# A change to a kernel

A Trainium2 kernel in raw Bass. Each change is traced through the code before it is run; then its result is given, and at the end why.

## The inputs

From the reference program:

~~~python
D_MODEL = 2048
BATCH = 1
SEQ = 256
DEPTH = 2
HEAD_DIM = 128
A_HEADS = 6
A_HALF = HEAD_DIM // 2
A_WIDTH = A_HEADS * HEAD_DIM
B_HEADS = 6
B_WIDTH = B_HEADS * HEAD_DIM
B_Q_RANK = 512
B_KV_RANK = 256
IDX_HEADS = 16
IDX_DIM = 64
TOPK_MAX = 256
C_GROUPS = 4
C_GROUP_DIM = 128
C_WIDTH = C_GROUPS * C_GROUP_DIM
CHUNK = 128
MIX_WIDTH = A_WIDTH + B_WIDTH + C_WIDTH
IN_SIZES = (A_WIDTH, A_WIDTH, A_WIDTH, B_Q_RANK, B_KV_RANK, IDX_DIM, IDX_HEADS, C_WIDTH, C_WIDTH)
IN_COLS = sum(IN_SIZES)
MEM_LEN = 256
X_HEADS = 4
X_DIM = 128
FFN_HIDDEN = ((-(-8 * D_MODEL // 3) + 255) // 256) * 256
REL_BUCKETS = 32
REL_MAX_DIST = 128
REL_HEADS = A_HEADS + B_HEADS
Q_BLOCK = 128
EPS = 1e-6
DEPTH_2 = 1
HEAD_DIM_2 = 64
N_Q_HEADS = D_MODEL // 128
N_KV_HEADS = 4
Q_PER_KV = N_Q_HEADS // N_KV_HEADS
ATTN_W = N_Q_HEADS * HEAD_DIM_2
KV_W = N_KV_HEADS * HEAD_DIM_2
WINDOW = 128
BLOCK = 128
SSM_W = D_MODEL // 2
GROUP = 16
N_GROUPS = SSM_W // GROUP
STATE = 64
NORM_EPS = 1e-6
def setup_inputs(seed=0):
    out = dict(first_inputs(seed))
    for name, value in second_inputs(seed + 1).items():
        if name != "x":
            out[name + "_2"] = value
    return out
def setup_inputs(seed=0):
    import zlib
    import numpy as np
    out = dict(_drawn_inputs(seed))
    spreads = {}
    factors = {'c_ln_g': 2.932,
     'c_ln_b': 6.368,
     'norm_w_2': 8.0,
     'q_norm_w_2': 8.0,
     'k_norm_w_2': 8.0,
     'sinks_2': 8.0,
     'A_re_2': 64.0,
     'A_im_2': 64.0,
     'log_dt_2': 64.0,
     'B_re_2': 64.0,
     'B_im_2': 64.0,
     'C_re_2': 64.0,
     'C_im_2': 64.0,
     'b_glu_2': 53.093}
    for name, (base, spread) in spreads.items():
        noise = np.random.default_rng([zlib.crc32(name.encode()), seed]).standard_normal(out[name].shape)
        drawn = base * np.exp(spread * noise) if base else spread * noise
        out[name] = __import__('jax').numpy.asarray(drawn.astype(out[name].dtype))
    for name, factor in factors.items():
        out[name] = (out[name] * factor).astype(out[name].dtype)
    return out
~~~

## The kernel

This version passes the check below. Parts that the changes do not touch are left out, as marked.

~~~python
import math
from contextlib import ExitStack
import concourse.bass as bass
import numpy as np
from concourse import mybir
F32 = mybir.dt.float32
F32R = mybir.dt.float32r
ALU = mybir.AluOpType
ACT = mybir.ActivationFunctionType
AX = mybir.AxisListType
P = 128
D = 2048
KD = D // P
T = 256
NT = T // P
# ... lines 16 to 23 left out
KU = 2
W = 512
SLOTS = 4
# ... lines 27 to 30 left out
        self.name, self.kchunks, self.width, self.form = name, kchunks, width, form
        self.unit, self.index = unit, index
        self.ku = KU * W // width if name in PACKED else KU
        self.units = kchunks // self.ku
        self.parity, self.turn = index % 2, index // 2
        self.end = unit + self.units
        self.blocks = width // P
def plan(specs):
    groups, unit = {}, 0
    for n, (name, kchunks, width, form) in enumerate(specs):
        groups[name] = Group(name, kchunks, width, form, unit, n)
# ... lines 42 to 44 left out
NJ = FF // W
START = [(f"mem_{a}{l}", KD, W, form) for l in range(L) for a, form in (("k", "C"), ("v", "T"))]
MG, MU = plan(START)
LAYER = [("cq", KD, W, "T"), ("ckv", KD, 336, "T"), ("qk0", KD, W, "C"), ("qi0", 4, W, "C"), ("uv1", 2, 256, "T"),
# ... lines 49 to 59 left out
LG, LU = plan(LAYER)
# ... lines 61 to 73 left out
SG, SU = plan(SECOND)
# ... lines 75 to 79 left out
    units = [("unit", g, n) for g in groups for n in range(g.units)]
# ... lines 81 to 135 left out
LTP = numbered(LTURNS)
NTP = len(LTP)
NCT = 8
# ... lines 139 to 176 left out
STP = numbered(STURNS + ([] if len(STURNS) % 2 == 0 else ["end"]))
# ... lines 178 to 186 left out
    def __init__(self, layer, turn=None):
        self.layer, self.turn = layer, turn
    def n(self, kind, count):
        per, step, before = COUNTS[kind] if isinstance(kind, str) else (kind, 0, 0)
        if self.layer is None:
            return count
        value = self.layer * per + (before + count)
        return value if self.turn is None or not step else self.turn * step + value
# ... lines 195 to 213 left out
def build(nc, stream, x, mem, x_cols, mem_cols, params, rows, post_g, sparams, sinks, onehot, rel, b_rows, c_pack, out,
          toep_scratch, mem_scratch, turn_scratch, map_scratch, b_scratch, u_scratch):
    ctx = ExitStack()
    with ctx:
        place = [nc.sbuf_base + (-nc.sbuf_base) % 512]
        base = place[0]
        ctx.enter_context(nc.sbuf_tensor("arena", [P, (nc.sbuf_usable_end - base) // 4 - 16], F32))
# ... lines 221 to 228 left out
        hi = [sb(f"hi{s}", [P, KU, W], F32R) for s in range(SLOTS)]
        lo = [sb(f"lo{s}", [P, KU, W], F32R) for s in range(SLOTS)]
        h = sb("h", [P, NT, D])
        x_at = place[0]
        xh = sb("xh", [P, KD, T], F32R)
        xl = sb("xl", [P, KD, T], F32R)
# ... lines 235 to 245 left out
        ident = sb("ident", [P, P])
# ... lines 247 to 266 left out
        cq = sb("cq", [P, NT, W])
# ... lines 268 to 347 left out
        acc = [ctx.enter_context(nc.psum_tensor(f"acc{n}", [P, NT, W], F32)) for n in range(2)]
        tp = [ctx.enter_context(nc.psum_tensor(f"tp{n}", [P, 4, T], F32)) for n in range(2)]
        accC = [a[:, :, :].rearrange("p a (b t) -> p (a b) t", t=T) for a in acc]
        def sem(name):
            return ctx.enter_context(nc.semaphore(name))
        raw_loaded = [sem(f"raw_loaded{s}") for s in range(SLOTS)]
        hi_done = sem("hi_done")
# ... lines 355 to 362 stand in the diff
        acc_read = [sem(f"acc_read{n}") for n in range(2)]
        tp_full = sem("tp_full")
        tp_read = [sem(f"tp_read{n}") for n in range(2)]
        const_ready = sem("const_ready")
# ... lines 367 to 389 left out
        h_quads = sem("h_quads")
# ... lines 391 to 396 left out
        out_roots = sem("out_roots")
        x_hi = sem("x_hi")
        x_pair = sem("x_pair")
        x_half = sem("x_half")
# ... lines 401 to 510 left out
        def take_turn(pe, pos, turn):
            pe.wait_ge(tp_read[turn % 2], pos.n("turn2", turn // 2 + 1))
            return tp[turn % 2]
        def see_turn(eng, pos, turn):
            eng.wait_ge(tp_full, pos.n("turn", turn + 1))
            return tp[turn % 2]
        def after_turn(eng, pos, turn):
            eng.wait_ge(tp_read[turn % 2], pos.n("turn2", turn // 2 + 2))
        def see_group(eng, pos, g):
            eng.wait_ge(unit_used, pos.n("unit", g.end + SLOTS))
            return (accC if g.form == "C" else acc)[g.parity]
        def after_group(eng, pos, g):
            eng.wait_ge(acc_read[g.parity], pos.n("acc", g.turn + 2))
# ... lines 524 to 552 left out
        def _(sp):
# ... lines 554 to 557 left out
            for s in range(SLOTS):
                sp.wait_ge(split_done, s + 1)
                sp.dma_start(flat(raw[s]), stream[s * P:(s + 1) * P, :]).then_inc(raw_loaded[s], 16)
                load_mem(s + 1, max(2, 4 * s), 4 * s + 4)
            with sp.Fori(1, (MU + L * LU + SU) // SLOTS) as i:
                for s in range(SLOTS):
                    sp.wait_ge(split_done, i * SLOTS + (s + 1))
# ... lines 565 to 572 left out
                else:
                    after_group(sp, Pos(L), SG["out3"])
                sp.dma_start(out[t * P:(t + 1) * P, 3 * W:4 * W], h[:, t, 3 * W:4 * W]).then_inc(out_stored, 16)
            sp.wait_ge(out_stored, 80)
# ... lines 577 to 585 stand in the diff
                            also_read()
                    if unit_ready is not None:
                        unit_ready(n)
                    if quad_ready is not None and n % 2 == 0:
                        quad_ready(n // 2)
                    s = (g.unit + n) % SLOTS
                    pe.wait_ge(split_done, pos.n("unit", g.unit + n + 1 + SLOTS))
                    for k in range(g.ku):
                        c = n * g.ku + k
                        if chunk_ready is not None:
                            chunk_ready(c)
                        first, final = c == 0, c == g.kchunks - 1
                        high, low = part_of(hi[s], g, k), part_of(lo[s], g, k)
                        if g.form == "T":
                            for t in range(NT):
                                o = a[:, t, 0:g.width]
                                ah, al = a_h[:, c, t * P:(t + 1) * P], a_l[:, c, t * P:(t + 1) * P]
                                nc.tensor.matmul(o, ah, high, start=first, stop=False)
                                nc.tensor.matmul(o, ah, low, start=False, stop=False)
                                last = nc.tensor.matmul(o, al, high, start=False, stop=final)
                        else:
                            for b in range(g.blocks):
                                o = a[:, b, :]
                                wh, wl = hi[s][:, k, b * P:(b + 1) * P], lo[s][:, k, b * P:(b + 1) * P]
                                nc.tensor.matmul(o, wh, a_h[:, c, :], start=first and b % 2 == 0, stop=False,
                                                 skip_group_check=True)
                                nc.tensor.matmul(o, wh, a_l[:, c, :], start=False, stop=False, skip_group_check=True)
                                last = nc.tensor.matmul(o, wl, a_h[:, c, :], start=False, stop=final,
                                                        skip_group_check=True)
                    last.then_inc(unit_used, 1)
            def first_unit(pos, g, a_h, a_l):
                s = g.unit % SLOTS
                pe.wait_ge(acc_read[g.parity], pos.n("acc", g.turn + 1))
                pe.wait_ge(hi_done, g.unit + 1)
                for c in range(g.ku):
                    for b in range(g.blocks):
                        o, wh = accC[g.parity][:, b, :], hi[s][:, c, b * P:(b + 1) * P]
                        nc.tensor.matmul(o, wh, a_h[:, c, :], start=c == 0 and b % 2 == 0, stop=False,
                                         skip_group_check=True)
                        nc.tensor.matmul(o, wh, a_l[:, c, :], start=False, stop=False, skip_group_check=True)
                pe.wait_ge(split_done, g.unit + 1 + SLOTS)
# ... lines 627 to 630 left out
                last.then_inc(unit_used, 1)
            def last_product(pos, g, a_h, a_l, also_read=None):
# ... lines 633 to 636 left out
                for t in range(NT):
                    for n in range(early, g.units):
                        if n == 0 and t == 0:
                            pe.wait_ge(acc_read[g.parity], pos.n("acc", g.turn + 1))
# ... lines 641 to 643 left out
                        if t == 0:
                            pe.wait_ge(split_done, pos.n("unit", g.unit + n + 1 + SLOTS))
                        for k in range(KU):
                            c = n * KU + k
                            ah, al = a_h[:, c, t * P:(t + 1) * P], a_l[:, c, t * P:(t + 1) * P]
# ... lines 649 to 652 left out
                        if t == NT - 1:
                            last.then_inc(unit_used, 1)
                    if t == 0:
                        last.then_inc(first_tile, 1)
            def tile_product(pos, g, a_h, a_l, tile_ready):
                pe.wait_ge(acc_read[g.parity], pos.n("acc", g.turn + 1))
                for t in range(NT):
                    tile_ready(t)
                    for n in range(g.units):
                        s = (g.unit + n) % SLOTS
                        if t == 0:
                            pe.wait_ge(split_done, pos.n("unit", g.unit + n + 1 + SLOTS))
                        for k in range(KU):
                            c = n * KU + k
                            o = acc[g.parity][:, t, :]
                            ah, al = a_h[:, c, t * P:(t + 1) * P], a_l[:, c, t * P:(t + 1) * P]
# ... lines 669 to 671 left out
                        if t == NT - 1:
                            last.then_inc(unit_used, 1)
            def transposes(pos, turn, blocks, begins=True, ends=True):
# ... lines 675 to 677 left out
                if ends:
                    last.then_inc(tp_full, 1)
            def norm(pos, k, tag, turns):
                def part(q, ts):
                    return [(c, t, y[:, t, (4 * q + c) * P:(4 * q + c + 1) * P]) for t in ts for c in range(4)]
                pe.wait_ge(in_rows, NT * k + 1)
                for q in (0, 1):
                    transposes(pos, turns[f"{tag}{q}"], part(q, (0,)), ends=False)
                pe.wait_ge(in_rows, NT * k + NT)
                for q in (0, 1):
                    transposes(pos, turns[f"{tag}{q}"], part(q, (1,)), begins=False)
                def quad_ready(q):
                    after_turn(pe, pos, turns[f"{tag}{q}"])
                    if q < 2:
                        transposes(pos, turns[f"{tag}{q + 2}"], part(q + 2, range(NT)))
                return quad_ready
# ... lines 694 to 705 stand in the diff
                def quad(q):
                    o = take_turn(pe, pos, turns[f"{tag}{q}"])
                    for t in range(NT):
# ... lines 709 to 750 stand in the diff
                def unit_ready(n):
                    if n % 2 == 0:
                        pe.wait_ge(x_half, pos.n(12, n // 2 + 1))
                    else:
                        after_turn(pe, pos, LTP[f"pre{n // 2}"])
                return unit_ready
# ... lines 757 to 766 left out
            pe.sem_inc(unit_used, SLOTS)
# ... lines 768 to 783 left out
            for n in range(MG["mem_v0"].units):
                product(pos, MG["mem_v0"], xh, xl, only=n)
                if n == 4:
                    pe.wait_ge(mem_spread, 1)
                    for t in range(NT):
                        transposes(pos, MTP[f"rsb{t}"], [(0, 0, rs_wide[:, t, :])])
            for n in range(MG["mem_k1"].units):
                product(pos, MG["mem_k1"], xh, xl, only=n, quad_ready=lambda q: pe.wait_ge(mem_split, q + 1))
# ... lines 792 to 807 stand in the diff
                            product(pos, g, ckh, ckl, only=n)
                    elif step == "rsb":
                        pe.wait_ge(rs_spread, pos.n(1, 1))
                        for t in range(NT):
                            transposes(pos, LTP[f"rsb{t}"], [(0, 0, rs_wide[:, t, :])])
                    elif step == "bq":
                        pe.wait_ge(lat_rows, pos.n(1, 1))
                        transposes(pos, LTP["bq"], [(c, t, cq[:, t, c * P:(c + 1) * P])
# ... lines 816 to 819 left out
                    elif step == "ix":
# ... lines 821 to 830 left out
                        last.then_inc(tp_full, 1)
                    elif step == "bL":
# ... lines 833 to 842 left out
                        last.then_inc(tp_full, 1)
                    elif step == "aL":
# ... lines 845 to 855 left out
                        last.then_inc(tp_full, 1)
# ... lines 857 to 861 left out
                    elif step == "bV":
# ... lines 863 to 872 left out
                        last.then_inc(tp_full, 1)
                    elif step == "aV":
# ... lines 875 to 887 left out
                        last.then_inc(tp_full, 1)
# ... lines 889 to 894 left out
                    elif step == "c":
                        pe.wait_ge(v_rows, pos.n(1, 1))
                        pe.wait_ge(cw_ready, pos.n(1, 1))
                        o = take_turn(pe, pos, LTP["c"])
                        for t in range(NT):
                            for g in range(4):
                                w = PC["c_w"].start + g * P
                                last = nc.tensor.matmul(o[:, g, t * P:(t + 1) * P], cv[:, t, g * P:(g + 1) * P],
# ... lines 903 to 910 stand in the diff
                pe.wait_ge(memkv_loaded, pos.n(32, 32))
                for i in range(NT):
                    o = take_turn(pe, pos, LTP[f"xL{i}"])
                    for hd in range(HX):
# ... lines 915 to 922 left out
                    last.then_inc(tp_full, 1)
                values = acc[LG["xq"].parity]
                for i in range(NT):
# ... lines 926 to 935 left out
                    last.then_inc(tp_full, 1)
                for i in range(NT):
                    for m in range(2):
                        pe.wait_ge(x_copied, pos.n(4, 2 * i + m + 1))
                        for hd in (2 * m, 2 * m + 1):
                            for b in range(NT):
                                last = nc.tensor.matmul(values[:, i, hd * P:(hd + 1) * P], vm[:, b, hd * P:(hd + 1) * P],
# ... lines 943 to 949 stand in the diff
                                                   for c in range(4) for t in range(NT)])
                def down(pos, j):
                    after_turn(pe, pos, LTP[f"h{j}"])
                    for n in range(4):
                        if n == 3 and j == NJ - 2:
                            across(pos, NJ - 1)
                        product(pos, LG[f"down{j}_{n}"], hTh, hTl)
                def hidden(pos, j):
                    product(pos, LG[f"gate{j}"], xh, xl)
# ... lines 959 to 965 stand in the diff
                        hidden(Pos(layer, turn), j)
                for j in (NJ - 2, NJ - 1):
                    hidden(pos, j)
                after_turn(pe, pos, LTP[f"h{NJ - 1}"])
                for n in range(3):
# ... lines 971 to 978 stand in the diff
                transposes(pos, STP[f"rsb{t}"], [(0, 0, rs_wide2[:, t, :])])
            product(pos, SG["kv"], xh, xl)
            for step, *at in SMIX:
                if step == "unit":
                    g, n = at
                    if g is SG["ap0"] and n == 0:
                        pe.wait_ge(ag_split, 2)
                    if g.kchunks == KD:
                        product(pos, g, xh, xl, only=n)
# ... lines 988 to 996 left out
                elif step == "wL":
# ... lines 998 to 1008 left out
                    last.then_inc(tp_full, 1)
# ... lines 1010 to 1014 left out
                elif step == "wV":
# ... lines 1016 to 1026 left out
                    last.then_inc(tp_full, 1)
                elif step == "inputs":
                    c, part = at
# ... lines 1030 to 1035 left out
                    last.then_inc(tp_full, 1)
                elif step == "outputs":
# ... lines 1038 to 1046 left out
                    last.then_inc(tp_full, 1)
# ... lines 1048 to 1069 left out
        class Splitter:
            LEAD = SLOTS - 1
# ... lines 1072 to 1077 left out
            def before(self, pos, g, n, limit):
                while self.next < min(g.unit + n + 1 + self.LEAD, limit):
                    self.split(pos, self.next)
                    self.next += 1
# ... lines 1082 to 1084 left out
        def _(act):
            def split(pos, u):
                s = u % SLOTS
                act.wait_ge(raw_loaded[s], pos.n("raw", 16 * (u // SLOTS + 1)))
                act.wait_ge(unit_used, pos.n("unit", u + 1))
                w = width_of(pos, u)
                nc.scalar.activation(hi[s][:, :, 0:w], raw[s][:, :, 0:w], ACT.Copy).then_inc(hi_done, 1)
# ... lines 1092 to 1110 left out
            def across_high(pos, tag, turns, gain, g):
                for q in range(4):
                    if q >= 2:
                        units.before(pos, g, 2 * q - 4, g.end)
                    o = see_turn(act, pos, turns[f"{tag}{q}"])
                    for c in range(4):
                        last = nc.scalar.activation(xh[:, 4 * q + c, :], o[:, c, :], ACT.Copy, scale=gain(4 * q + c))
                    last.then_inc(x_hi, 1)
            def norm(pos, k, tag, turns, gain, src, g):
# ... lines 1120 to 1134 stand in the diff
                squares_in(pos, h, k)
            def squares_out(pos, branch, groups, added=False):
                for n, g in enumerate(groups):
                    a = acc[g.parity]
                    if n == 3:
                        units.before(pos, g, g.units + (not added) - units.LEAD, LU + SLOTS)
                        act.wait_ge(first_tile, pos.n(3, branch + 1))
                    elif added and n == 2:
                        units.before(pos, g, g.units - 2, LU + SLOTS)
# ... lines 1144 to 1149 left out
                    for t in range(NT):
                        if added and n == 2 and t == 0:
                            hold(act, y_third, pos.n(1, 1), passed)
                        elif added and n == 2:
                            hold(act, acc_read[g.parity], pos.n("acc", g.turn + 2), passed)
                        if added and n == 3:
                            hold(act, y_half, pos.n(2, t + 1), passed)
                        elif not added and n == 3 and t == 1:
                            see_group(act, pos, g)
                        elif not added and n < 3 and t == 1:
                            hold(act, y_taken, pos.n(6, 3 * branch + n + 1), passed)
                        act.drain()
                        last = nc.scalar.activation(junk[:, 0:W], y[:, t, n * W:(n + 1) * W] if added else a[:, t, :],
# ... lines 1163 to 1173 stand in the diff
                for c in range(heads):
                    z = lg[k % 2][:, c, 0:S]
                    last = nc.scalar.activation(z, z, ACT.Exp, bias=nmx[k % 2][:, c:c + 1],
                                                accum_out=sm[k % 2][:, c:c + 1])
# ... lines 1178 to 1186 left out
            for q in range(4):
                if q:
                    units.before(pos, MG["mem_k0"], (-3, -2, -1, 1)[q], MU)
                if q == 3:
                    act.wait_ge(toep_full, 1)
                    nc.scalar.activation(toep[:, :], acc[1][0:12, 0, 0:TOEP], ACT.Copy).then_inc(toep_copied, 1)
                for c in range(4):
# ... lines 1194 to 1199 left out
                    last = nc.scalar.activation(xh[:, 4 * q + c, :], memT[:, 4 * q + c, :], ACT.Copy,
                                                scale=mem_g(0, 4 * q + c))
# ... lines 1202 to 1221 left out
            for q in range(4):
# ... lines 1223 to 1225 left out
                act.wait_ge(unit_used, g.unit + 2 * q + 2 + SLOTS)
# ... lines 1227 to 1229 left out
            def mem_values(l):
# ... lines 1231 to 1234 left out
                for t in range(NT):
                    last = nc.scalar.activation(memkv[:, l, 1, t * W:(t + 1) * W], a[:, t, :], ACT.Copy,
                                                scale=rs[:, t:t + 1])
# ... lines 1238 to 1257 left out
            for q in range(4):
                g = MG["mem_v1"]
                units.before(pos, g, 2 * q + 1, MU + SLOTS)
                act.wait_ge(unit_used, g.unit + 2 * q + 2 + SLOTS)
                for c in range(4 * q, 4 * q + 4):
                    last = nc.scalar.activation(xh[:, c, :], xT[:, c, :], ACT.Copy, scale=pcol("mix_pre_g", c))
                    if c % 2:
                        last.then_inc(x_pair, 1)
# ... lines 1266 to 1272 left out
            for layer in range(L):
# ... lines 1274 to 1282 left out
                for step, *at in MIX:
# ... lines 1284 to 1330 left out
                    elif step == "ix":
# ... lines 1332 to 1337 left out
                        nc.scalar.activation(lg[n % 2][:, :, 0:P * (i + 1)], o[:, :, 0:P * (i + 1)], ACT.Relu,
                                             scale=float(64 ** -0.5)).then_inc(tp_read[LTP[f"ix{i}_{b}"] % 2], 1)
# ... lines 1340 to 1450 left out
                else:
                    act.dma_start(craw[:, :, :, :].rearrange("p m s w -> p (m s w)"), c_pack).then_inc(craw_loaded, 16)
                    for j in range(1, NJ):
# ... lines 1454 to 1459 left out
                        if makes:
                            if c == 0:
                                act.wait_ge(maps_made, 1)
                            for half in range(2):
                                units.before(pos, LG[f"gate{j}"], 2 * half, LU + SLOTS)
                                act.drain()
                                for b in range(2 * half, 2 * half + 2):
                                    n = 4 * c + b
                                    nc.scalar.activation(turn_a[:, b, :], iota[:, :], ACT.Copy, scale=ssm[:, 3, n:n + 1])
                                    last = nc.scalar.activation(turn_b[:, b, :], iota[:, :], ACT.Identity,
                                                                scale=ssm[:, 5, n:n + 1], bias=round_)
# ... lines 1471 to 1549 left out
            for step, *at in SMIX:
# ... lines 1551 to 1624 left out
                elif step == "b_spread":
# ... lines 1626 to 1628 left out
                    for q in range(2):
                        at_ = SC["halves"].start + q
                        last = nc.scalar.activation(wide[:, :, 64 * q:64 * q + 64], b_part[:, :, :], ACT.Copy,
                                                    scale=spar[0:96, at_:at_ + 1])
# ... lines 1633 to 1680 left out
        def _(dve):
            def split(pos, u):
                s = u % SLOTS
                dve.wait_ge(hi_done, pos.n("unit", u + 1))
                w = width_of(pos, u)
                nc.vector.tensor_tensor(lo[s][:, :, 0:w], raw[s][:, :, 0:w], hi[s][:, :, 0:w].bitcast(F32),
                                        ALU.subtract).then_inc(split_done, 1)
            units = Splitter(split)
            def norm(pos, k, tag, turns, gain, src, g, keep=None):
                for t in range(NT):
                    dve.wait_ge(in_roots, pos.n("norm", NT * k + t + 1))
# ... lines 1692 to 1694 left out
                for q in range(4):
                    if q >= 2:
                        units.before(pos, g, 2 * q - 4, g.end)
                    dve.wait_ge(x_hi, pos.n("hi", HIS.get(f"{tag}{q}", q) + 1))
# ... lines 1699 to 1704 left out
                    last.then_inc(tp_read[turns[f"{tag}{q}"] % 2], 1)
            def gains(n):
                return gpost[:, n * W:(n + 1) * W].unsqueeze(1).to_broadcast([P, NT, W])
            def branch_out(pos, k, groups, add=False):
# ... lines 1709 to 1713 left out
                for n, g in enumerate(groups):
# ... lines 1715 to 1726 left out
                    part = y[:, :, n * W:(n + 1) * W]
# ... lines 1728 to 1730 left out
                    if not add and n < 3:
                        nc.vector.tensor_tensor(part[:, 1, :], a[:, 1, :], row_gain, ALU.mult).then_inc(y_taken, 1)
# ... lines 1733 to 1735 left out
                    elif not add:
# ... lines 1737 to 1739 left out
                        dve.wait_ge(out_roots, pos.n(6, 2 * k + 1))
# ... lines 1741 to 1744 left out
                    elif n < 2:
                        nc.vector.tensor_tensor(part, part, a[:, :, :], ALU.add).then_inc(acc_read[g.parity], 1)
                        dve.wait_ge(out_squares, pos.n(15, 5 * k + n + 1))
                        nc.vector.tensor_tensor(part, part, gains(n), ALU.mult)
                    elif n == 2:
                        nc.vector.tensor_tensor(part[:, 0, :], part[:, 0, :], a[:, 0, :], ALU.add).then_inc(y_third, 1)
                        nc.vector.tensor_tensor(part[:, 1, :], part[:, 1, :], a[:, 1, :], ALU.add)\
                          .then_inc(acc_read[g.parity], 1)
                    else:
                        nc.vector.tensor_tensor(part[:, 0, :], part[:, 0, :], a[:, 0, :], ALU.add).then_inc(y_half, 1)
                        first_sums()
                        units.before(pos, g, g.units - units.LEAD, LU + SLOTS)
                        see_group(dve, pos, g)
                        nc.vector.tensor_tensor(part[:, 1, :], part[:, 1, :], a[:, 1, :], ALU.add).then_inc(y_half, 1)
# ... lines 1759 to 1766 stand in the diff
                    nc.vector.scalar_tensor_tensor(h[:, 0, cols], y[:, 0, cols], prs[:, 0:1], h[:, 0, cols],
                                                   ALU.mult, ALU.add).then_inc(h_quads, 1)
            def add_quad(q, add=False):
                cols = slice(q * W, (q + 1) * W)
                if q == 3 and add:
                    nc.vector.tensor_tensor(y[:, :, cols], y[:, :, cols], gains(q), ALU.mult)
                if add:
                    dve.drain()
                for t in range(NT):
# ... lines 1776 to 1788 stand in the diff
                            dve.wait_ge(x_pair, pos.n(24, 8 * k + 2 * q + c // 2 + 1))
                        last = nc.vector.scalar_tensor_tensor(xl[:, 4 * q + c, :], o[:, c, :], gain(4 * q + c),
# ... lines 1791 to 1805 stand in the diff
                nc.vector.tensor_scalar(nmx[k % 2][:, 0:heads], mx[k % 2][:, 0:heads], -scale, None, ALU.mult)\
                  .then_inc(max_ready, 1)
            dve.sem_inc(split_done, SLOTS)
            for n in range(2):
                dve.sem_inc(acc_read[n], 1)
                dve.sem_inc(tp_read[n], 1)
            pos = Pos(None)
            dve.wait_ge(par2_loaded, 16)
            mem_g = lambda l, c: spar[:, SC["mem_g"].start + l * KD + c:SC["mem_g"].start + l * KD + c + 1]
# ... lines 1815 to 1832 left out
            for q in range(4):
# ... lines 1834 to 1842 left out
                if q == 2:
                    for t in range(NT):
                        o = see_turn(dve, pos, MTP[f"rsb{t}"])
                        nc.vector.tensor_copy(rsb[:, t * P:(t + 1) * P], o[:, 0, 0:P])\
                          .then_inc(tp_read[MTP[f"rsb{t}"] % 2], 1)
# ... lines 1848 to 1911 left out
            for layer in range(L):
# ... lines 1913 to 1925 left out
                for step, *at in MIX:
# ... lines 1927 to 1985 left out
                    elif step == "top":
                        i, first, final = at
# ... lines 1988 to 2619 left out
    blocks = {}
# ... lines 2621 to 2624 left out
        blocks[name] = w_in[:, lo_:hi_]
# ... lines 2626 to 2657 left out
    w_in, at, blocks = a["w_in_2"], 0, {}
# ... lines 2659 to 2693 left out
        blocks = layer_blocks(a, l)
        stream += [units_of(blocks[name], g) for name, g in LG.items()]
    second = second_blocks(a)
# ... lines 2697 to 2726 left out
~~~

## The check

Each version is built for the chip and then run in the instruction-level simulator with its race detector on. The run must end, and the outputs must be finite and agree with the reference within bounds. A version can fail by a data race, a semaphore race, a deadlock, NaN or inf, wrong values, a read of memory that it has not written, or a refusal by the build. The simulator fills memory that was never written with NaN and refuses most reads of bytes that still belong to an earlier tile.

## Change 1, to the kernel above

~~~diff
--- before.py
+++ after.py
@@ -355,8 +355,9 @@
         split_done = sem("split_done")
         out_first = sem("out_first")
         h_first = sem("h_first")
-        tp_first = sem("tp_first")
-        x_low_first = sem("x_low_first")
+        tp_early = sem("tp_early")
+        tile_high = sem("tile_high")
+        tile_low = sem("tile_low")
         q_first = sem("q_first")
         q_second = sem("q_second")
         unit_used = sem("unit_used")
@@ -577,9 +578,9 @@
         @block.tensor
         def _(pe):
             def product(pos, g, a_h, a_l, only=None, quad_ready=None, unit_ready=None, also_read=None,
-                        chunk_ready=None):
+                        chunk_ready=None, begin=0):
                 a = (accC if g.form == "C" else acc)[g.parity]
-                for n in range(g.units) if only is None else (only,):
+                for n in range(begin, g.units) if only is None else (only,):
                     if n == 0:
                         pe.wait_ge(acc_read[g.parity], pos.n("acc", g.turn + 1))
                         if also_read is not None:
@@ -694,12 +695,13 @@
             def stay_warm(into, src, n):
                 for _ in range(n):
                     nc.tensor.matmul(acc[into][:, 0, :], src[:, 0, 0:P], src[:, 0:2, :], start=True, stop=True)
-            FILL_IN = {0: (6, 3, 3), 1: (1, 4, 3), 2: (3, 3, 3)}
-            def raw_norm(pos, k, tag, turns, g):
+            FILL_IN = {0: (6, 2), 1: (1, 2), 2: (3, 2)}
+            def raw_start(pos, k, tag, turns, g):
                 src = cqh if k else h2h
-                before, between, behind = FILL_IN[k]
-                def tile(o, q, t):
-                    for c in range(4):
+                before, between = FILL_IN[k]
+                a = (accC if g.form == "C" else acc)[g.parity]
+                def tile(o, q, t, chunks=range(4)):
+                    for c in chunks:
                         last = nc.tensor.transpose(o[:, c, t * P:(t + 1) * P],
                                                    h[:, t, (4 * q + c) * P:(4 * q + c + 1) * P], ident[:, :])
                     return last
@@ -709,42 +711,57 @@
                         pe.wait_ge(h_quads, pos.n(24, 8 * k + 2 * q + t + 1))
                         last = tile(o, q, t)
                     last.then_inc(tp_full, 1)
-                both = [take_turn(pe, pos, turns[f"{tag}{q}"]) for q in (0, 1)]
+                def chunk(c, t):
+                    s, k_ = (g.unit + c // KU) % SLOTS, c % KU
+                    pe.wait_ge(tile_low, pos.n(24, 8 * k - 8 + 4 * t + c + 1))
+                    part = slice(t * P, (t + 1) * P)
+                    ah, al = xh[:, c, part], xl[:, c, part]
+                    if g.form == "T":
+                        o = a[:, t, :]
+                        nc.tensor.matmul(o, ah, hi[s][:, k_, :], start=c == 0, stop=False)
+                        nc.tensor.matmul(o, ah, lo[s][:, k_, :], start=False, stop=False)
+                        return nc.tensor.matmul(o, al, hi[s][:, k_, :], start=False, stop=False)
+                    for b in range(g.blocks):
+                        o = a[:, b, part]
+                        wh, wl = hi[s][:, k_, b * P:(b + 1) * P], lo[s][:, k_, b * P:(b + 1) * P]
+                        nc.tensor.matmul(o, wh, ah, start=c == 0 and t == 0 and b % 2 == 0, stop=False,
+                                         skip_group_check=True)
+                        nc.tensor.matmul(o, wl, ah, start=False, stop=False, skip_group_check=True)
+                        last = nc.tensor.matmul(o, wh, al, start=False, stop=False, skip_group_check=True)
+                    return last
+                first, second = [take_turn(pe, pos, turns[f"{tag}{q}"]) for q in (0, 1)]
                 pe.wait_ge(acc_read[g.parity], pos.n("acc", g.turn + 1))
                 if k:
                     pe.wait_ge(out_squares, pos.n(15, 5 * (k - 1) + 3))
                 stay_warm(g.parity, src, before)
-                for q in (0, 1):
-                    pe.wait_ge(h_quads, pos.n(24, 8 * k + q + 1))
-                    tile(both[q], q, 0)
+                pe.wait_ge(h_quads, pos.n(24, 8 * k + 1))
+                tile(first, 0, 0).then_inc(tp_early, 1)
+                pe.wait_ge(h_quads, pos.n(24, 8 * k + 2))
+                tile(second, 1, 0)
                 stay_warm(g.parity, src, between)
-                pe.wait_ge(h_first, pos.n(3, k))
                 for c in range(4):
-                    if c == 2:
+                    if c % KU == 0:
+                        pe.wait_ge(split_done, pos.n("unit", g.unit + c // KU + 1 + SLOTS))
+                    if c == 3:
+                        pe.wait_ge(h_first, pos.n(3, k))
+                        tile(first, 0, 1, (0, 1)).then_inc(tp_early, 1)
                         pe.wait_ge(h_quads, pos.n(24, 8 * k + 3))
-                    last = nc.tensor.transpose(both[0][:, c, P:2 * P], h[:, 1, c * P:(c + 1) * P], ident[:, :])
-                    if c == 1:
-                        last.then_inc(tp_first, 1)
-                last.then_inc(tp_full, 1)
-                def unit_ready(n):
-                    q = n // 2
-                    if n == 0:
-                        stay_warm(g.parity, src, behind)
-                        pe.wait_ge(x_low_first, pos.n(3, k))
-                    elif n % 2 == 0:
+                        tile(first, 0, 1, (2, 3)).then_inc(tp_full, 1)
+                    chunk(c, 0)
+                pe.wait_ge(h_quads, pos.n(24, 8 * k + 4))
+                tile(second, 1, 1).then_inc(tp_full, 1)
+                for c in range(4):
+                    last = chunk(c, 1)
+                    if c % KU == KU - 1:
+                        last.then_inc(unit_used, 1)
+                def chunk_ready(c):
+                    q = c // 4
+                    if c % 4 == 0:
                         pe.wait_ge(x_half, pos.n(12, 4 * k + q + 1))
-                    else:
-                        if n == 1:
-                            pe.wait_ge(h_quads, pos.n(24, 8 * k + 4))
-                            tile(both[1], 1, 1).then_inc(tp_full, 1)
+                    elif c % 4 == 2:
                         after_turn(pe, pos, turns[f"{tag}{q}"])
-                        if q < 2:
-                            quad(q + 2)
-                return unit_ready
-            def second_chunk(pos, k):
-                def chunk_ready(c):
-                    if c == 1:
-                        pe.wait_ge(x_half, pos.n(12, 4 * k + 1))
+                    elif c % 4 == 3 and q < 3:
+                        quad(q + 1)
                 return chunk_ready
             def given_rows(pos):
                 pe.sem_inc(tp_full, 4)
@@ -792,16 +809,19 @@
             product(pos, MG["mem_v1"], xh, xl)
             for layer in range(L):
                 pos = Pos(layer)
-                ready = raw_norm(pos, 0, "pre", LTP, LG["cq"]) if layer else given_rows(pos)
+                ready = {"chunk_ready": raw_start(pos, 0, "pre", LTP, LG["cq"])} if layer else \
+                    {"unit_ready": given_rows(pos)}
                 for step, *at in MIX:
                     if step == "unit":
                         g, n = at
                         if g is LG["qi0"] and n == 0:
                             after_turn(pe, pos, LTP["bq"])
                             after_turn(pe, pos, LTP["bkv"])
-                        if g.kchunks == KD:
-                            product(pos, g, xh, xl, only=n, unit_ready=ready if g is LG["cq"] else None,
-                                    chunk_ready=second_chunk(pos, 0) if g is LG["cq"] else None)
+                        if g is LG["cq"]:
+                            if layer == 0 or n >= 4 // KU:
+                                product(pos, g, xh, xl, only=n, **ready)
+                        elif g.kchunks == KD:
+                            product(pos, g, xh, xl, only=n)
                         elif g.kchunks == 4:
                             product(pos, g, cqh, cql, only=n)
                         else:
@@ -903,8 +923,8 @@
                                                         par[:, w:w + P], start=True, stop=True)
                         last.then_inc(tp_full, 1)
                 branch_products(pos, 0, "wo", xh, xl, lambda q: pe.wait_ge(mix_split, pos.n(4, q + 1)))
-                ready = raw_norm(pos, 1, "xpre", LTP, LG["xq"])
-                product(pos, LG["xq"], xh, xl, unit_ready=ready, chunk_ready=second_chunk(pos, 1))
+                ready = raw_start(pos, 1, "xpre", LTP, LG["xq"])
+                product(pos, LG["xq"], xh, xl, chunk_ready=ready, begin=4 // KU)
                 free = LG["xo0"]
                 pe.wait_ge(acc_read[free.parity], pos.n("acc", free.turn + 1))
                 stay_warm(free.parity, xl, 3)
@@ -943,7 +963,7 @@
                                                         xz[i][:, hd, b * P:(b + 1) * P], start=b == 0, stop=b == 1)
                     last.then_inc(x_values, 1)
                 branch_products(pos, 1, "xo", cqh, cql)
-                ready = raw_norm(pos, 2, "fpre", LTP, LG["gate0"])
+                ready = raw_start(pos, 2, "fpre", LTP, LG["gate0"])
                 def across(pos, j):
                     pe.wait_ge(gated, pos.n("gated", j + 1))
                     transposes(pos, LTP[f"h{j}"], [(c, t, hm[j % 2][:, t, c * P:(c + 1) * P])
@@ -959,7 +979,7 @@
                     across(pos, j - 1)
                     product(pos, LG[f"up{j}"], xh, xl)
                     down(pos, j - 1)
-                product(pos, LG["gate0"], xh, xl, unit_ready=ready, chunk_ready=second_chunk(pos, 2))
+                product(pos, LG["gate0"], xh, xl, chunk_ready=ready, begin=4 // KU)
                 product(pos, LG["up0"], xh, xl)
                 with pe.Fori(0, (NJ - 1) // 2 - 1) as turn:
                     for j in (1, 2):
@@ -971,8 +991,8 @@
                     product(pos, LG[f"down{NJ - 1}_{n}"], h2h, h2l)
                 last_product(pos, LG[f"down{NJ - 1}_3"], h2h, h2l)
             pos = Pos(L)
-            ready = raw_norm(pos, 0, "norm", STP, SG["q0"])
-            product(pos, SG["q0"], xh, xl, unit_ready=ready, chunk_ready=second_chunk(pos, 0))
+            ready = raw_start(pos, 0, "norm", STP, SG["q0"])
+            product(pos, SG["q0"], xh, xl, chunk_ready=ready, begin=4 // KU)
             product(pos, SG["q1"], xh, xl)
             pe.wait_ge(rs_spread, pos.n(1, 1))
             for t in range(NT):
@@ -1120,15 +1140,20 @@
                 squares_in(pos, src, k)
                 across_high(pos, tag, turns, gain, g)
             def raw_norm(pos, k, tag, turns, gain, g):
-                for q in range(4):
-                    if q:
-                        units.before(pos, g, 2 * q - 2, g.end)
-                    o = tp[turns[f"{tag}{q}"] % 2]
+                o = tp[turns[f"{tag}0"] % 2]
+                for t in range(NT):
+                    part = slice(t * P, (t + 1) * P)
+                    act.wait_ge(tp_early, pos.n(6, 2 * k - 1 + t))
                     for c in range(4):
-                        if q == 0 and c == 0:
-                            act.wait_ge(tp_first, pos.n(3, k))
-                        elif c == (2 if q == 0 else 0):
-                            see_turn(act, pos, turns[f"{tag}{q}"])
+                        if t == 1 and c == 2:
+                            see_turn(act, pos, turns[f"{tag}0"])
+                        nc.scalar.activation(xh[:, c, part], o[:, c, part], ACT.Copy, scale=gain(c)).then_inc(tile_high, 1)
+                    if t == 0:
+                        units.before(pos, g, 0, g.end)
+                for q in range(1, 4):
+                    units.before(pos, g, 2 * q - 2, g.end)
+                    o = see_turn(act, pos, turns[f"{tag}{q}"])
+                    for c in range(4):
                         last = nc.scalar.activation(xh[:, 4 * q + c, :], o[:, c, :], ACT.Copy, scale=gain(4 * q + c))
                         if c % 2:
                             last.then_inc(x_pair, 1)
@@ -1163,11 +1188,12 @@
                                                     ACT.Square, scale=D ** -0.5, accum_out=pss[:, t, n:n + 1])
                         if n == 3:
                             last.then_inc(out_squares, 1)
+                            if t == 0 and added:
+                                units.before(pos, g, g.units + 1 - units.LEAD, LU + SLOTS)
                         elif not added and t == 0:
                             last.then_inc(first_squares, 1)
                     if n < 3:
                         last.then_inc(out_squares, 1)
-                units.before(pos, groups[3], groups[3].units, LU + SLOTS)
             def exps(pos, n, k, heads):
                 S = P * (PAIRS[k][0] + 1)
                 act.wait_ge(max_ready, n)
@@ -1759,8 +1785,6 @@
                         dve.drain().then_inc(acc_read[g.parity], 1)
                         dve.wait_ge(out_roots, pos.n(6, 2 * k + 1))
                         add_first_tile()
-                dve.drain()
-                dve.wait_ge(out_roots, pos.n(6, 2 * k + 2))
             def add_first_tile():
                 for q in (0, 1):
                     cols = slice(q * W, (q + 1) * W)
@@ -1776,13 +1800,30 @@
                     nc.vector.scalar_tensor_tensor(h[:, t, cols], y[:, t, cols], prs[:, t:t + 1], h[:, t, cols],
                                                    ALU.mult, ALU.add).then_inc(h_quads, 1)
             def raw_norm(pos, k, tag, turns, gain, g, add=False):
+                o = tp[turns[f"{tag}0"] % 2]
+                def low(c, t):
+                    part = slice(t * P, (t + 1) * P)
+                    dve.wait_ge(tile_high, pos.n(24, 8 * k - 8 + 4 * t + c + 1))
+                    return nc.vector.scalar_tensor_tensor(xl[:, c, part], o[:, c, part], gain(c),
+                                                          xh[:, c, part].bitcast(F32), ALU.mult, ALU.subtract)
+                for c in range(4):
+                    if c == 2:
+                        units.before(pos, g, -2, g.end)
+                    low(c, 0).then_inc(tile_low, 1)
+                dve.drain()
+                dve.wait_ge(out_roots, pos.n(6, 2 * k))
                 for n in range(2):
                     cols = slice(n * W // 2, (n + 1) * W // 2)
                     nc.vector.scalar_tensor_tensor(h[:, 1, cols], y[:, 1, cols], prs[:, 1:2], h[:, 1, cols],
                                                    ALU.mult, ALU.add).then_inc((h_first, h_quads)[n], 1)
                 nc.vector.scalar_tensor_tensor(h[:, 1, W:2 * W], y[:, 1, W:2 * W], prs[:, 1:2], h[:, 1, W:2 * W],
                                                ALU.mult, ALU.add).then_inc(h_quads, 1)
-                for q in range(4):
+                for c in range(4):
+                    low(c, 1).then_inc(tile_low, 1)
+                dve.drain().then_inc(tp_read[turns[f"{tag}0"] % 2], 1)
+                dve.sem_inc(x_half, 1)
+                units.before(pos, g, -1, g.end)
+                for q in range(1, 4):
                     o = tp[turns[f"{tag}{q}"] % 2]
                     for c in range(4):
                         if c % 2 == 0:
@@ -1791,15 +1832,14 @@
                                                               xh[:, 4 * q + c, :].bitcast(F32), ALU.mult, ALU.subtract)
                         if c == 1:
                             last.then_inc(x_half, 1)
-                        elif q == 0 and c == 0:
-                            last.then_inc(x_low_first, 1)
                     last.then_inc(tp_read[turns[f"{tag}{q}"] % 2], 1)
-                    if q == 0 and add:
+                    units.before(pos, g, q - 1 if q < 3 else 2 * q, g.end)
+                    if q == 1 and add:
                         late = y[:, :, 2 * W:3 * W]
                         nc.vector.tensor_tensor(late, late, gains(2), ALU.mult)
-                    if q < 2:
-                        add_quad(q + 2, add)
-                    units.before(pos, g, 2 * q, g.end)
+                    if q < 3:
+                        add_quad(q + 1, add)
+                        units.before(pos, g, q, g.end)
             def maxima(k, src, heads, S, scale):
                 nc.vector.tensor_reduce(mx[k % 2][:, 0:heads], src, AX.X, ALU.max)
                 dve.drain()
~~~

### Trace

1. The hunks in order.
 - Semaphores: `tp_first` and `x_low_first` go; `tp_early`, `tile_high` and `tile_low` come.
 - `product`: gains `begin=0`, so the unit loop can start late.
 - `raw_norm` on the tensor queue becomes `raw_start`. It transposes quad 0 by row tile into `tp`, multiplies chunks 0..3 per row tile (`chunk`) into `acc[g.parity]`, increments `unit_used` twice, and returns a `chunk_ready`. `second_chunk` goes.
 - Four call sites (cq, xq, gate0, q0): skip units 0 and 1 through `begin=4 // KU` or `n >= 4 // KU`.
 - Scalar `raw_norm`: quad 0 becomes eight half-width activations on `tile_high`; quads 1..3 keep `x_pair`.
 - `squares_out`: the closing `units.before` goes; a smaller one comes after t = 0 when `added`.
 - Vector `branch_out`: the closing drain and `out_roots` wait move into `raw_norm`.
 - Vector `raw_norm`: eight `low` instructions for quad 0 on `tile_low`, one `sem_inc(x_half, 1)`, then quads 1..3. `add_quad` and `units.before` are moved.

2. New counters. The first raw norm is layer 0, k = 1, since layer 0's k = 0 uses `given_rows`. The tensor queue adds 2 to `tp_early`; the waits are `pos.n(6, 2 * k - 1 + t)` = 1 and 2. At k = 2 they are 3 and 4; at layer 1, k = 0, they are 5 and 6. `Pos(2)` gives 11 and 12. `tile_high` and `tile_low` gain 8 per norm against `8 * k - 8 + 4 * t + c + 1`: 1..8 at k = 1, 9..16 at k = 2, 17..24 at layer 1, k = 0. All three close.

3. PSUM banks of `tp`. `[P, 4, T]` fp32 puts c = 0, 1 in the first bank and c = 2, 3 in the second. Does a transpose of row tile 1 meet a reader of row tile 0? The Trainium skill's PSUM page says that two engines in one bank and quadrant collide whatever the columns. Before `tile(first, 0, 1, (0, 1))` the tensor queue has waited for `tile_low` 3, which covers the first bank, and for `h_first`. That semaphore comes from a vector instruction after the drain that follows `low(3, 0)`, so the second bank's readers are done too. ScalarE's c = 0, 1 reads for t = 1 start at the second `tp_early` while `(2, 3)` writes the other bank. ScalarE's c = 2 waits in `see_turn`. No collision.

4. Accumulation bits. Form T starts each `a[:, t, :]` bank at c = 0. Form C starts at c = 0, t = 0, even b, clearing a whole bank shared by blocks b and b + 1. The t = 1 columns then find clear bits and overwrite; b + 1 does the same. `stay_warm` writes bank 0 earlier, and its set bits are cleared by that start. `product` resumes at c = 4 with `first` false. The sums are kept.

5. `unit_used` and splits, with u = `g.unit`. `chunk(1, 1)` and `chunk(3, 1)` add one each, matching the two skipped units. In `squares_out` the non-added path reaches `end + 2` at n = 3; the added path reaches it after t = 0 through `g.units + 1 - units.LEAD`. The high parts of u and u + 1 thus precede the vector queue's `units.before(pos, g, -2, g.end)`. ScalarE's `units.before(pos, g, 0, g.end)` after its first row tile needs units u - 2 and u - 1 used, and both precede `raw_start` on the tensor queue. How `units.next` crosses a layer boundary stands in lines left out; the first raw norm, inside layer 0, does not depend on it.

6. `out_roots`. The old end wait for branch k was `2 * k + 2`; the new one in `raw_norm` with k + 1 is `2 * k`, the same number. Across a layer, `Pos(layer + 1)` with k = 0 gives 6 more than the old layer base, again the same. The producers are not printed, but the count is unchanged.

7. `x_half`. The tensor queue waits for `pos.n(12, 4 * k + q + 1)` at c = 4, 8, 12. At layer 0, k = 1 these are 6, 7, 8. Quad 0's share is now `dve.sem_inc(x_half, 1)`, and quads 1..3 add one each at c = 1. Four per norm is preserved.

8. `x_pair`. Is quad 0's share preserved here as well? Before the change ScalarE ran `for q in range(4)` with `if c % 2: last.then_inc(x_pair, 1)`, giving 8 per norm. After it, quad 0 ends only in `.then_inc(tile_high, 1)`, and the loop holding `x_pair` is `for q in range(1, 4)`, giving 6. The vector wait lies between two hunks and is unchanged: `dve.wait_ge(x_pair, pos.n(24, 8 * k + 2 * q + c // 2 + 1))`. No `sem_inc(x_pair, ...)` is added in either `raw_norm`, although `x_half` received one.

9. Base value of `x_pair`. The mem_v1 block increments it for each odd c over 16 chunks, which gives 8. That is the 8 assumed for layer 0, k = 0. In the old code the first wait at k = 1 (q = 0, c = 0) was for 9, met by the first pair of that norm, so the base is consistent.

10. Run at layer 0, k = 1. ScalarE finishes quad 0 with `x_pair` = 8. It sees quad 1 (`tp_full` from `tile(second, 1, 1)`) and raises `x_pair` to 9 and 10. VectorE finishes `low(3, 1)`, drains, raises `x_half` to 5, and enters q = 1, c = 0. The wait is for 8 + 2 + 0 + 1 = 11.
 To reach 11, ScalarE must finish c = 1 of quad 2, behind `see_turn(act, pos, turns[f"{tag}2"])`. That needs `quad(2)` on the tensor queue, which `chunk_ready` calls only at c = 7.
 The tensor queue is stopped at c = 4, waiting for `x_half` 6. That comes from VectorE's q = 1, c = 1 instruction, which stands behind the wait for 11.

11. Can anything break this cycle? `quad(2)` also needs `h_quads` from `add_quad(2)`, placed after VectorE's quad 1, so a second edge points the same way. No printed instruction on another queue adds to `x_pair` there. Even if quad 2 were available, this norm would end at 14 while the last wait (q = 3, c = 2) is for 16. The block closes on itself: VectorE waits for ScalarE, ScalarE for the tensor queue, and the tensor queue for VectorE.

12. Weighing. Counters, banks, accumulation starts and unit splits trace through in the printed lines up to this point. The missing two increments of `x_pair` are met at the first raw norm, on every schedule, before any output is stored. The forecast is a deadlock at xpre of layer 0, with VectorE waiting for 11 on a semaphore that stays at 10.

Verdict before the run: it deadlocks (chance of passing: 3 in 100).

### Result

The version failed with a data race.

~~~text
PsumBankConflict: PSUM bank conflict (core 0): DVE READ(tp1) and the earlier Activation READ(tp1) both use PSUM bank 6, partitions 0-31, and nothing orders them: the earlier instruction is Activation instruction #336 and engine DVE is only synchronized with Activation instructions through #335.
Prior Instruction I-15160 : ACT Activation out=[dt.float32r@xh_62_set+256:[[4096, 128], [1, 128]]] in=[dt.float32@tp1_set+256:[[1024, 128], [1, 128]], 0, dt.float32@par_66_set+17:[[569, 128], [1, 1]], 0] func=ActivationFunctionType.Copy  update:S[tile_high]++1
Current Instruction I-19601 : DVE TensorScalarPtr wait:S[tile_high]>=1 out=[dt.float32r@xl_63_set:[[4096, 128], [1, 128]]] in=[dt.float32@tp1_set:[[1024, 128], [1, 128]], dt.float32@par_66_set+16:[[569, 128], [1, 1]], dt.float32@xh_62_set:[[4096, 128], [1, 128]]] op0=AluOpType.mult reverse0=False op1=AluOpType.subtract reverse1=False apply_transpose=False is_tensor_scalar_addr=False is_scalar_tensor_tensor=True is_tensor_tensor_scan=False negate_second_output=False  update:S[tile_low]++1
~~~

## Trying a fix

DVE's first `low(0, 0)` reads chunk 0 of `tp1` after `tile_high` >= 1, counting only Activation #335. Activation #336 reads chunk 1 there, offset 256. With T = 256, chunks 0 and 1 fill one 2 KiB bank, the message's bank 6, and two engines may not read it together. Step 3 checked readers against transposes, not ScalarE against VectorE. The change's `c + 1` wait set this off; the old `x_pair` wait covered a bank. The same slip stands at c = 2 and for t = 1. The repair must count both chunks of the bank: 2 or 4 within a tile, in that one wait. Steps 8 to 11 found a second fault, two lost `x_pair` increments per norm; ScalarE can supply both, keeping totals for any left-out wait.

~~~diff
--- before.py
+++ after.py
@@ -1151,4 +1151,5 @@
                     if t == 0:
                         units.before(pos, g, 0, g.end)
+                act.sem_inc(x_pair, 2)
                 for q in range(1, 4):
                     units.before(pos, g, 2 * q - 2, g.end)
@@ -1804,5 +1805,5 @@
                 def low(c, t):
                     part = slice(t * P, (t + 1) * P)
-                    dve.wait_ge(tile_high, pos.n(24, 8 * k - 8 + 4 * t + c + 1))
+                    dve.wait_ge(tile_high, pos.n(24, 8 * k - 8 + 4 * t + c // 2 * 2 + 2))
                     return nc.vector.scalar_tensor_tensor(xl[:, c, part], o[:, c, part], gain(c),
                                                           xh[:, c, part].bitcast(F32), ALU.mult, ALU.subtract)
~~~

VectorE enters a bank only after both ScalarE reads of it for that row tile; the next row tile's reads already follow VectorE through `tile_low` and `h_first`. ScalarE needs nothing from VectorE inside a pair, so the later waits add no cycle. `x_pair` gains 8 per norm again, so the wait for 11 is met by quad 1. The remaining risk is a split or semaphore order in left-out lines that the early stop hid; passing is likelier than not. Chance of passing: 77 in 100.

The patched version passed the check.

The pass confirms the two hunks together; neither was run alone, and the patched version was not run on a chip. The raised `tile_high` wait cures the conflict. It gives up overlapping VectorE's `low` on a bank's first chunk with ScalarE's read of the second, which the bank rule forbids. The `act.sem_inc(x_pair, 2)` changes no data. The hang could also be mended in VectorE's `x_pair` wait, by counting 6 per norm and 18 per layer above the base of 8, provided that no left-out line waits for the old totals.

## Why change 1 failed

The rule is in the Trainium skill's PSUM page: any two of TensorE, ScalarE and VectorE that access one bank and quadrant at the same time collide, reads against reads included. Before the change ScalarE raised `x_pair` after each odd chunk, so VectorE entered a bank only when both its chunks had been read. A chip that overlaps the two reads raises `PSUM_COLLISION` and mostly returns wrong data, so a chip would be harmed too.

The trace in hindsight. Step 3 went wrong. It cited the bank rule but asked only "does a transpose of row tile 1 meet a reader of row tile 0?", and closed with "No collision". TensorE's writes were tested against the readers; the two readers were not tested against each other. Step 12 repeated this for banks, and so forecast the deadlock where the run stopped earlier, at the bank conflict.

The bank map already stood in step 3. Setting the wait of `low(0, 0)` beside ScalarE's next read would have shown the conflict.

Steps 8 to 11 found a second fault that the code supports: `x_pair` gains 6 per norm against waits that count 8. The failing run stopped before it, and the patched version mends it in the same try, so no run shows the hang itself.

To carry over. When a change makes a handoff on PSUM finer, between any two of TensorE, ScalarE and VectorE, compare each wait with the 2 KiB bank and the 32-partition quadrant: any two accesses by different engines to one bank and quadrant must be ordered one after the other, even when both only read.
